# Reordering of independent work on three engines: the start-up square roots on ScalarE, the closing combine loop on VectorE, and the first modulation matmuls on TensorE

A Trainium2 kernel in raw Bass, reviewed for correctness before it was run.

## The reference

~~~python
import jax, jax.numpy as jnp
from jax import lax
import numpy as np
D_MODEL = 1024
BATCH = 1
SEQ = 512
DEPTH = 1
LRU_WIDTH = D_MODEL // 2
LRU_HEADS = 8
LRU_HEAD_DIM = LRU_WIDTH // LRU_HEADS
CONV_WIDTH = 4
LRU_C = 8.0
POOL_WIDTH = D_MODEL // 2
POOL_WINDOWS = (2, 4, 8, 16)
POOL_GROUPS = len(POOL_WINDOWS)
POOL_GROUP_DIM = POOL_WIDTH // POOL_GROUPS
MIX_WIDTH = LRU_WIDTH + POOL_WIDTH
IN_WIDTH = 2 * LRU_WIDTH + POOL_WIDTH
N_EXPERTS = 32
TOP_K = 4
D_EXPERT = D_MODEL
SWIGLU_LIMIT = 7.0
SWIGLU_ALPHA = 1.702
EXPERT_BLOCK = 256
NORM_EPS = 1e-6
kernel_name = "hybrid_rglru_pool_moe_adaln"
def rms_norm(x, g):
    x32 = x.astype(jnp.float32)
    y = x32 * lax.rsqrt(jnp.mean(x32 * x32, axis=-1, keepdims=True) + NORM_EPS)
    return (y * g.astype(jnp.float32)).astype(x.dtype)
def modulate(h, shift, scale):
    return h * (1.0 + scale[:, None, :]) + shift[:, None, :]
def causal_depthwise_conv(x, w, b):
    S = x.shape[1]
    xp = jnp.pad(x, ((0, 0), (CONV_WIDTH - 1, 0), (0, 0)))
    y = b
    for k in range(CONV_WIDTH):
        s0 = CONV_WIDTH - 1 - k
        y = y + xp[:, s0:s0 + S] * w[k]
    return y
def _lin_combine(e1, e2):
    a1, b1 = e1
    a2, b2 = e2
    return a1 * a2, a2 * b1 + b2
def rg_lru(x, gate_a_w, gate_a_b, gate_x_w, gate_x_b, lam):
    B, S, _ = x.shape
    xh = x.reshape(B, S, LRU_HEADS, LRU_HEAD_DIM)
    r = jax.nn.sigmoid(jnp.einsum('bshi,hij->bshj', xh, gate_a_w).reshape(B, S, LRU_WIDTH) + gate_a_b)
    i = jax.nn.sigmoid(jnp.einsum('bshi,hij->bshj', xh, gate_x_w).reshape(B, S, LRU_WIDTH) + gate_x_b)
    log_a = -LRU_C * r.astype(jnp.float32) * jax.nn.softplus(-lam.astype(jnp.float32))
    a = jnp.exp(log_a)
    mult = jnp.sqrt(-jnp.expm1(2.0 * log_a))
    bterm = mult * (i * x).astype(jnp.float32)
    _, h = lax.associative_scan(_lin_combine, (a, bterm), axis=1)
    return h.astype(x.dtype)
def causal_pool_mixer(x, pool_w, pool_b, pool_scale):
    B, S, C = x.shape
    x32 = x.astype(jnp.float32)
    cs = jnp.pad(jnp.cumsum(x32, axis=1), ((0, 0), (1, 0), (0, 0)))
    t = jnp.arange(S)
    outs = []
    for g, w in enumerate(POOL_WINDOWS):
        lo, hi = g * POOL_GROUP_DIM, (g + 1) * POOL_GROUP_DIM
        csg = cs[..., lo:hi]
        lagged = jnp.pad(csg[:, :S + 1 - w], ((0, 0), (w - 1, 0), (0, 0)))
        count = jnp.minimum(t + 1, w).astype(jnp.float32)[None, :, None]
        outs.append((csg[:, 1:] - lagged) / count - x32[..., lo:hi])
    p = jnp.concatenate(outs, axis=-1).reshape(B, S, POOL_GROUPS, POOL_GROUP_DIM)
    y = jnp.einsum('bsgc,gcd->bsgd', p, pool_w.astype(jnp.float32)).reshape(B, S, C) + pool_b
    return (y * pool_scale).astype(x.dtype)
def clamped_swiglu(u):
    glu = jnp.minimum(u[..., ::2], SWIGLU_LIMIT)
    lin = jnp.clip(u[..., 1::2], -SWIGLU_LIMIT, SWIGLU_LIMIT)
    return glu * jax.nn.sigmoid(SWIGLU_ALPHA * glu) * (lin + 1.0)
def moe_ffn(h, router_w, router_b, w1, b1, w2, b2):
    B, S, D = h.shape
    T = B * S
    ht = h.reshape(T, D)
    logits = (ht @ router_w + router_b).astype(jnp.float32)
    top_val, top_idx = lax.top_k(logits, TOP_K)
    gates = jax.nn.softmax(top_val, axis=-1)
    flat_e = top_idx.reshape(-1).astype(jnp.int32)
    flat_tok = jnp.arange(T * TOP_K, dtype=jnp.int32) // TOP_K
    flat_w = gates.reshape(-1)
    order = jnp.argsort(flat_e)
    sorted_e = flat_e[order]
    counts = jnp.bincount(flat_e, length=N_EXPERTS).astype(jnp.int32)
    starts = jnp.cumsum(counts) - counts
    padded = (counts + EXPERT_BLOCK - 1) // EXPERT_BLOCK * EXPERT_BLOCK
    pad_ends = jnp.cumsum(padded)
    pad_starts = pad_ends - padded
    rank = jnp.arange(T * TOP_K, dtype=jnp.int32) - starts[sorted_e]
    dest = pad_starts[sorted_e] + rank
    n_blocks = -(-(T * TOP_K) // EXPERT_BLOCK) + N_EXPERTS
    cap = n_blocks * EXPERT_BLOCK
    tok_buf = jnp.full((cap,), T, dtype=jnp.int32).at[dest].set(flat_tok[order])
    w_buf = jnp.zeros((cap,), jnp.float32).at[dest].set(flat_w[order])
    block_start = jnp.arange(n_blocks, dtype=jnp.int32) * EXPERT_BLOCK
    block_e = jnp.minimum(jnp.searchsorted(pad_ends, block_start, side='right'), N_EXPERTS - 1)
    h_pad = jnp.concatenate([ht, jnp.zeros((1, D), ht.dtype)], axis=0)
    def expert_block(args):
        idx, wt, e = args
        xb = h_pad[idx]
        u = xb @ w1[e] + b1[e]
        y = clamped_swiglu(u) @ w2[e] + b2[e]
        return y.astype(jnp.float32) * wt[:, None]
    y = lax.map(expert_block, (tok_buf.reshape(n_blocks, EXPERT_BLOCK),
                               w_buf.reshape(n_blocks, EXPERT_BLOCK), block_e))
    out = jnp.zeros((T + 1, D), jnp.float32).at[tok_buf].add(y.reshape(cap, D))[:T]
    return out.reshape(B, S, D).astype(h.dtype)
def setup_inputs(seed: int = 0) -> dict:
    key = jax.random.key(seed)
    ks = jax.random.split(key, 28)
    f32 = jnp.float32
    nrm = lambda k, shape, s: jax.random.normal(k, shape, f32) * s
    gain = lambda k: 1.0 + 0.05 * jax.random.normal(k, (DEPTH, D_MODEL), f32)
    u = jax.random.uniform(ks[13], (DEPTH, LRU_WIDTH), f32, minval=0.9, maxval=0.999)
    p = u ** (1.0 / LRU_C)
    lru_lambda = jnp.log(p) - jnp.log1p(-p)
    return {
        "x": nrm(ks[0], (BATCH, SEQ, D_MODEL), 1.0),
        "c": nrm(ks[1], (BATCH, D_MODEL), 1.0),
        "w_ada": nrm(ks[2], (DEPTH, D_MODEL, 6 * D_MODEL), D_MODEL ** -0.5),
        "b_ada": nrm(ks[3], (DEPTH, 6 * D_MODEL), 0.02),
        "norm_mix_pre": gain(ks[4]),
        "norm_mix_post": gain(ks[5]),
        "w_in": nrm(ks[6], (DEPTH, D_MODEL, IN_WIDTH), D_MODEL ** -0.5),
        "conv_w": nrm(ks[7], (DEPTH, CONV_WIDTH, LRU_WIDTH), CONV_WIDTH ** -0.5),
        "conv_b": nrm(ks[8], (DEPTH, LRU_WIDTH), 0.02),
        "gate_a_w": nrm(ks[9], (DEPTH, LRU_HEADS, LRU_HEAD_DIM, LRU_HEAD_DIM), LRU_HEAD_DIM ** -0.5),
        "gate_a_b": nrm(ks[10], (DEPTH, LRU_WIDTH), 0.02),
        "gate_x_w": nrm(ks[11], (DEPTH, LRU_HEADS, LRU_HEAD_DIM, LRU_HEAD_DIM), LRU_HEAD_DIM ** -0.5),
        "gate_x_b": nrm(ks[12], (DEPTH, LRU_WIDTH), 0.02),
        "lru_lambda": lru_lambda,
        "pool_w": nrm(ks[14], (DEPTH, POOL_GROUPS, POOL_GROUP_DIM, POOL_GROUP_DIM), POOL_GROUP_DIM ** -0.5),
        "pool_b": nrm(ks[15], (DEPTH, POOL_WIDTH), 0.02),
        "pool_scale": 1.0 + 0.05 * jax.random.normal(ks[16], (DEPTH, POOL_WIDTH), f32),
        "w_out": nrm(ks[17], (DEPTH, MIX_WIDTH, D_MODEL), MIX_WIDTH ** -0.5),
        "norm_ffn_pre": gain(ks[18]),
        "norm_ffn_post": gain(ks[19]),
        "router_w": nrm(ks[20], (DEPTH, D_MODEL, N_EXPERTS), D_MODEL ** -0.5),
        "router_b": nrm(ks[21], (DEPTH, N_EXPERTS), 0.01),
        "expert_w1": nrm(ks[22], (DEPTH, N_EXPERTS, D_MODEL, 2 * D_EXPERT), D_MODEL ** -0.5),
        "expert_b1": nrm(ks[23], (DEPTH, N_EXPERTS, 2 * D_EXPERT), 0.02),
        "expert_w2": nrm(ks[24], (DEPTH, N_EXPERTS, D_EXPERT, D_MODEL), D_EXPERT ** -0.5),
        "expert_b2": nrm(ks[25], (DEPTH, N_EXPERTS, D_MODEL), 0.02),
    }
def reference(x, c, w_ada, b_ada, norm_mix_pre, norm_mix_post, w_in, conv_w, conv_b,
              gate_a_w, gate_a_b, gate_x_w, gate_x_b, lru_lambda, pool_w, pool_b, pool_scale,
              w_out, norm_ffn_pre, norm_ffn_post, router_w, router_b,
              expert_w1, expert_b1, expert_w2, expert_b2):
    c_act = jax.nn.silu(c)
    for l in range(DEPTH):
        mod = c_act @ w_ada[l] + b_ada[l]
        shift_m, scale_m, gate_m, shift_f, scale_f, gate_f = jnp.split(mod, 6, axis=-1)
        h = modulate(rms_norm(x, norm_mix_pre[l]), shift_m, scale_m)
        u = h @ w_in[l]
        xa = u[..., :LRU_WIDTH]
        ga = u[..., LRU_WIDTH:2 * LRU_WIDTH]
        xb = u[..., 2 * LRU_WIDTH:]
        xa = causal_depthwise_conv(xa, conv_w[l], conv_b[l])
        ya = rg_lru(xa, gate_a_w[l], gate_a_b[l], gate_x_w[l], gate_x_b[l], lru_lambda[l]) * jax.nn.gelu(ga)
        yb = causal_pool_mixer(xb, pool_w[l], pool_b[l], pool_scale[l])
        mix = jnp.concatenate([ya, yb], axis=-1) @ w_out[l]
        x = x + gate_m[:, None, :] * rms_norm(mix, norm_mix_post[l])
        h = modulate(rms_norm(x, norm_ffn_pre[l]), shift_f, scale_f)
        f = moe_ffn(h, router_w[l], router_b[l], expert_w1[l], expert_b1[l], expert_w2[l], expert_b2[l])
        x = x + gate_f[:, None, :] * rms_norm(f, norm_ffn_post[l])
    return x
_drawn_inputs = setup_inputs
def setup_inputs(seed=0):
    import zlib
    import numpy as np
    out = dict(_drawn_inputs(seed))
    spreads = {}
    factors = {'gate_a_b': 5.559,
     'gate_x_b': 4.89,
     'pool_b': 3.29,
     'router_b': 3.249,
     'expert_b1': 5.988,
     'expert_b2': 8.0}
    for name, (base, spread) in spreads.items():
        noise = np.random.default_rng([zlib.crc32(name.encode()), seed]).standard_normal(out[name].shape)
        drawn = base * np.exp(spread * noise) if base else spread * noise
        out[name] = __import__('jax').numpy.asarray(drawn.astype(out[name].dtype))
    for name, factor in factors.items():
        out[name] = (out[name] * factor).astype(out[name].dtype)
    return out
~~~

## The kernel before

This version passed the check below.

Parts that the change does not touch are left out, as marked.

~~~python
import concourse.bass as bass
from concourse import mybir
from contextlib import ExitStack
def hybrid_layer(nc, x, c, w_ada, b_ada, norm_mix_pre, norm_mix_post, w_in, conv_w, conv_b, gate_a_w, gate_a_b,
                 gate_x_w, gate_x_b, lru_lambda, pool_w, pool_b, pool_scale, w_out, norm_ffn_pre, norm_ffn_post,
                 router_w, router_b, expert_w1, expert_b1, expert_w2, expert_b2, out):
    fp32, i32, u32 = mybir.dt.float32, mybir.dt.int32, mybir.dt.uint32
    ALU, ACT, AX = mybir.AluOpType, mybir.ActivationFunctionType, mybir.AxisListType
    P = 128
    T, D = x.shape[1], x.shape[2]
    TT = T // P
    KT = D // P
    E, F2 = expert_w1.shape[1], expert_w1.shape[3]
    F = F2 // 2
    TOPK = 4
    FT = w_in.shape[2] // P // 3
    CONV = conv_w.shape[1]
    LRU_C, EPS, LIMIT, ALPHA = 8.0, 1e-6, 7.0, 1.702
    J = 4
    H = 32
    QW = D // J
    QM = QW // P
    UW = F2 // J
    N2 = 2
    HW = D // N2
    YP = N2 * H
    STEPS_MAX = T * TOPK // (2 * H) + E
    NQ = 2 * STEPS_MAX + 4
    EMPTY = 1 << 20
    PADC, PADP = CONV - 1, 15
    h_rows = nc.dram_tensor("h_rows", (T * J, QW), fp32).ap()
    y_rows = nc.dram_tensor("y_rows", (T * TOPK * N2, HW), fp32).ap()
    h_store = h_rows.rearrange("(t j) c -> t (j c)", j=J)
    y_load = y_rows.rearrange("(t r) c -> t (r c)", r=TOPK * N2)
    w_ada_v = w_ada[0].rearrange("(k p) n -> p k n", p=P)
    w_in_v = w_in[0].rearrange("(k p) n -> p k n", p=P)
# ... lines 37 to 40 left out
    with ctx:
        def sb(name, shape, dt=fp32):
            return ctx.enter_context(nc.sbuf_tensor(name, shape, dt))
        def sem(name):
            return ctx.enter_context(nc.semaphore(name))
# ... lines 46 to 49 left out
        OV = sb("OV", [P, 6656])
# ... lines 51 to 53 left out
        ones = sb("ones", [P, P])
        gates = sb("gates", [P, TT, TOPK])
        src_cur = sb("src_cur", [P, 2], i32)
        dst_cur = [sb("dst_cur_a", [YP, 1], i32), sb("dst_cur_b", [YP, 1], i32)]
        stat = sb("stat", [P, 8, TT])
        router_bias = sb("router_bias", [P, E])
        def carver(area):
# ... lines 61 to 75 left out
        HALF = KT // 2
        A_lo, A_hi = flat(W1[:, 0, 0:HALF, :]), flat(W1[:, 0, HALF:KT, :])
        B_lo, B_hi = flat(W1[:, 1, 0:HALF, :]), flat(W1[:, 1, HALF:KT, :])
        ADA_RING, AK = 3, 2
# ... lines 80 to 110 left out
        B_HI = B_hi.shape[1]
# ... lines 112 to 114 left out
        TK = TT * TOPK
        take = carver(B_hi)
        slot_val = take(TK, NQ)
        hot_t = take(TK, P)
        hot_e = take(TT, TOPK, E)
        route_tmp = take(TK, E)
        catT = carver(OV)(KT, T)
# ... lines 122 to 140 left out
        tk_i = take(3, TK).bitcast(i32)
        top_d = take(TT, TOPK)
        top_e = take(TT, TOPK)
        idx_f = take(2, NQ)
        idx_e = take(NQ)
# ... lines 146 to 158 left out
        counts = OV[0:1, 6656 - 4 * E:6656].rearrange("p (a e) -> p a e", a=4).bitcast(i32)
        y_all = carver(flat(W1[:, 0, :, :]))(TT, TOPK, D)
        fin = carver(B_lo)(TT, D)
        fin_junk = carver(B_hi)(D)
        bank = [ctx.enter_context(nc.psum_tensor(f"bank{i}", [P, 512], fp32)) for i in range(8)]
        R = 4
# ... lines 165 to 194 left out
        c_sig_ok = sem("c_sig_ok")
        c_ok = sem("c_ok")
        lam_abs_ok = sem("lam_abs_ok")
        lam_exp_ok = sem("lam_exp_ok")
# ... lines 199 to 258 left out
        moe_done = sem("moe_done")
        y_in = sems("y_in", TT)
        y_first = sem("y_first")
        f_sum = sem("f_sum")
        f_sq = sem("f_sq")
        f_scaled = sem("f_scaled")
# ... lines 265 to 267 left out
        COL = {name: CONV * FT + n * FT for n, name in enumerate(
# ... lines 269 to 271 left out
        GELU = 2.0 * (2.0 / 3.141592653589793) ** 0.5
# ... lines 273 to 304 left out
        BIAS_INC = (J + N2) * 16
        @block.sync
        def _(sp):
# ... lines 308 to 318 left out
            PIECES = KT // AK
# ... lines 320 to 363 left out
            with sp.Fori(1, E // 2) as pair:
                for slot in range(2):
# ... lines 366 to 371 left out
                    with sp.If(load > 0):
                        s = sp.snap(step, min_val=0, max_val=STEPS_MAX)
                        n = sp.snap(full, min_val=0, max_val=STEPS_MAX)
                        for k in range(KT):
                            if k < 2:
                                for v in range(2):
                                    value = sp.snap(landed[v], min_val=16, max_val=16 * E)
                                    sp.wait_ge(w1_in[v][KT - 2 + k], value)
                                    apart(sp)
                            else:
                                value = sp.snap(landed[slot], min_val=16, max_val=16 * E)
                                sp.wait_ge(w1_in[slot][k - 2], value)
# ... lines 384 to 399 left out
            for i in range(TT):
                sp.dma_start(y_all[:, i, :, :].rearrange("p k d -> p (k d)"), y_load[i * P:(i + 1) * P, :])\
                    .then_inc(y_in[i], 16)
            for i in range(TT):
                sp.wait_ge(out_ok, i + 1)
                sp.dma_start(out[0, i * P:(i + 1) * P, :], fin[:, i, :]).then_inc(out_stored, 16)
            sp.wait_ge(out_stored, 16 * TT)
        @block.gpsimd
        def _(pool):
# ... lines 409 to 433 left out
            L = T + PADP
# ... lines 435 to 449 left out
            IMP = dict(allow_small_or_imprecise_dtypes=True)
            nc.gpsimd.iota(iota_q, [[1, NQ]], base=0, channel_multiplier=0, **IMP).then_inc(route_const, 1)
            nc.gpsimd.iota(iota_t, [[0, J], [1, H]], base=0, channel_multiplier=0, **IMP).then_inc(route_const, 1)
            nc.gpsimd.iota(iota_e, [[1, E]], base=0, channel_multiplier=0, **IMP).then_inc(route_const, 1)
            nc.gpsimd.iota(tok_no, [[P * TOPK, TT], [1, TOPK]], base=1, channel_multiplier=TOPK, **IMP)\
                .then_inc(route_const, 1)
            link(nc.gpsimd.memset(upper, 1.0))
# ... lines 457 to 474 left out
            def scatter(hf, n, step):
# ... lines 476 to 480 left out
                pool.indirect_dma_start(y_rows, bass.IndirectOffsetOnAxis(ap=dst_cur[hf][:, 0:1], axis=0), y_sb[hf], None,
                                        bounds_check=T * TOPK * N2 - 1, oob_is_err=False).then_inc(y_stored[hf], 16)
            NOTHING = NQ // 2 - 1
            for hf in range(2):
                nc.gpsimd.memset(y_sb[hf], 0.0).then_inc(y_ok[hf], 1)
            scatter(1, 0, NOTHING)
            gather(0)
            step, full = pool.alloc_register("pool_step"), pool.alloc_register("pool_full")
            before, before_halves = pool.alloc_register("pool_before"), pool.alloc_register("pool_before_halves")
            pool.reg_mov(step, 0)
            pool.reg_mov(full, 0)
            pool.reg_mov(before, NOTHING)
            pool.reg_mov(before_halves, 0)
            def scatter_before():
                s = pool.snap(step, min_val=0, max_val=STEPS_MAX)
                at = pool.snap(before, min_val=0, max_val=NOTHING)
                scatter(0, s, at)
                with pool.If(pool.snap(before_halves, min_val=0, max_val=T // H) > 1):
                    n = pool.snap(full, min_val=0, max_val=STEPS_MAX)
                    at = pool.snap(before, min_val=0, max_val=NOTHING)
                    scatter(1, n + 1, at)
                    pool.reg_add(full, full, 1)
            with pool.Fori(0, E) as e:
                n_steps = pool.value_load(counts[0:1, 0, bass.ds(e, 1)], min_val=0, max_val=T // (2 * H))
                n_halves = pool.value_load(counts[0:1, 1, bass.ds(e, 1)], min_val=0, max_val=T // H)
                with pool.If(n_steps > 0):
                    with pool.Fori(0, n_steps) as k:
                        s = pool.snap(step, min_val=0, max_val=STEPS_MAX)
                        pool.wait_ge(xT_ps, s + 1)
                        apart(pool)
                        gather(s + 1)
                        scatter_before()
                        pool.reg_mov(before, step)
                        pool.reg_mov(before_halves, n_halves - 2 * k)
                        pool.reg_add(step, step, 1)
                pool.nop()
            scatter_before()
            s = pool.snap(step, min_val=0, max_val=STEPS_MAX)
            n = pool.snap(full, min_val=0, max_val=STEPS_MAX)
            pool.wait_ge(y_stored[0], 16 * s + 16)
            pool.wait_ge(y_stored[1], 16 * n + 16)
            apart(pool)
            pool.drain().then_inc(moe_done, 1)
            for i in range(TT):
                pool.wait_ge(f_scaled, i + 1)
                nc.gpsimd.tensor_tensor(fin[:, i, :], fin[:, i, :], x1[:, i, :], ALU.add).then_inc(out_ok, 1)
        @block.scalar
        def _(act):
            link = linker(act, act_chain)
            vecs = [(0, conv_w[0].rearrange("k (f p) -> (k f) p", p=P))]
            at = CONV * FT
            for v in (conv_b, gate_a_b, gate_x_b, lru_lambda, pool_b, pool_scale):
                vecs.append((at, v[0].rearrange("(f p) -> f p", p=P)))
                at += FT
            vecs.append((at, c[0].rearrange("(k p) -> k p", p=P)))
            for at, v in vecs:
                act.dma_start(vec_rows[at:at + v.shape[0], :], v).then_inc(vec_in, 16)
            for i in range(TT):
                act.wait_ge(x_in[i], 16)
                nc.scalar.activation(hT[:, 2 * i:2 * i + 2, :].rearrange("p a b -> p (a b)"), x1[:, i, :], ACT.Square,
                                     accum_out=stat[:, 0, i:i + 1]).then_inc(x_sq, 1)
            roots = [0]
            def root(v):
                roots[0] += 1
                act.wait_ge(ms_ok, roots[0])
                nc.scalar.activation(v, v, ACT.Sqrt).then_inc(rms_ok, 1)
            act.wait_ge(cols_ok, 1)
            nc.scalar.activation(c_sig, c_col, ACT.Sigmoid).then_inc(c_sig_ok, 1)
            act.wait_ge(lam_abs_ok, 1)
            nc.scalar.activation(lru_c[:, 1, :], lru_c[:, 0, :], ACT.Exp, scale=-1.0).then_inc(lam_exp_ok, 1)
            for i in range(TT):
                root(stat[:, 1, i:i + 1])
            def take_out(what):
                n = number[what]
                act.wait_ge(prod, n + 1)
                return bank[n % R]
            act.wait_ge(mod_col_ok, 1)
            act.wait_ge(x_sq, TT)
            for k in range(KT):
                ps = take_out(("xT", k))
                nc.scalar.activation(hT[:, k, :], ps[:, :], ACT.Identity, bias=mod_col[:, 0, k // QM, k % QM:k % QM + 1],
                                     scale=mod_col[:, 1, k // QM, k % QM:k % QM + 1]).then_inc(evac, 1)
            for f in range(FT):
                ps = take_out(("xa", f))
                if f >= 2:
                    act.wait_ge(conv_ok, f - 1)
                nc.scalar.activation(xa_pad[:, f % 2, PADC:], ps[:, :], ACT.Copy).then_inc(evac, 1)
            act.wait_ge(pads_ok, 1)
            for f in range(FT):
                ps = take_out(("xb", f))
                if f >= 2:
                    act.wait_ge(pool_ok, f - 1)
                nc.scalar.activation(xb_pad[:, f % 2, PADP:], ps[:, :], ACT.Copy).then_inc(evac, 1)
            act.wait_ge(lru_c_ok, 1)
            for f in range(FT):
                ps = take_out(("r", f))
                if f:
                    act.wait_ge(lru_in, 3 * f)
                nc.scalar.activation(rgate, ps[:, :], ACT.Sigmoid, bias=col("gate_a_b", f)).then_inc(evac, 1)
                ps = take_out(("i", f))
                if f >= 2:
                    act.wait_ge(lru_ok, f - 1)
                nc.scalar.activation(igate[:, f % 2, :], ps[:, :], ACT.Sigmoid, bias=col("gate_x_b", f)).then_inc(evac, 1)
                act.wait_ge(evac, number["i", f] + 1)
                nc.scalar.activation(decay[:, f % 2, :], rgate, ACT.Exp, scale=lru_c[:, 5, f:f + 1]).then_inc(lru_in, 1)
                nc.scalar.activation(decay2[:, f % 2, :], rgate, ACT.Exp, scale=lru_c[:, 6, f:f + 1]).then_inc(lru_in, 1)
                nc.scalar.activation(tanh_m[:, f % 2, :], rgate, ACT.Tanh, scale=lru_c[:, 7, f:f + 1]).then_inc(lru_in, 1)
                act.wait_ge(m2_ok, f + 1)
                nc.scalar.activation(tanh_m[:, f % 2, :], tanh_m[:, f % 2, :], ACT.Sqrt).then_inc(root_ok, 1)
                ps = take_out(("ga", f))
                if f >= 2:
                    act.wait_ge(gel_ok, f - 1)
                nc.scalar.activation(ga[:, f % 2, :], ps[:, :], ACT.Copy).then_inc(evac, 1)
                if f >= 1:
                    act.wait_ge(gel_in, f)
                    nc.scalar.activation(gel, gel, ACT.Sigmoid, scale=GELU).then_inc(gel_sig, 1)
            act.wait_ge(gel_in, FT)
            nc.scalar.activation(gel, gel, ACT.Sigmoid, scale=GELU).then_inc(gel_sig, 1)
            for f in range(FT):
                ps = take_out(("pool", f))
                nc.scalar.activation(catT[:, FT + f, :], ps[:, :], ACT.Identity, bias=pool_pb[:, f:f + 1],
                                     scale=col("pool_scale", f)).then_inc(evac, 1)
            bc_to = [bc[:, 0, :], bc[:, 1, :], bc[:, 2, :], gate_f_bc[:, :]]
            act.wait_ge(gel_ok, FT)
            act.wait_ge(pool_ok, FT)
            for v in range(4):
                act.wait_ge(bc_ps, v + 1)
                for n in range(2):
                    nc.scalar.activation(bc_to[v][:, n * 512:(n + 1) * 512], bank[4 + 2 * (v % 2) + n][:, :], ACT.Copy)\
                        .then_inc(bc_ok, 1)
            def x1_square(i):
                act.wait_ge(x1_ok, i + 1)
                nc.scalar.activation(junk, x1[:, i, :], ACT.Square, accum_out=stat[:, 5, i:i + 1]).then_inc(x1_sq, 1)
                act.wait_ge(x1_sq, i + 1)
                root(stat[:, 6, i:i + 1])
            for what in order[number["mix", 0, 0]:]:
                ps = take_out(what)
                i = what[1]
                if what[0] == "mix":
                    n = what[2]
                    if i >= 2:
                        act.wait_ge(x1_ok, i - 1)
                    link(nc.scalar.activation(junk[:, 0:512], ps[:, :], ACT.Square, accum_out=stat[:, 2 + n, i:i + 1]))
                    nc.scalar.activation(mixb[:, i % 2, n * 512:(n + 1) * 512], ps[:, :], ACT.Copy).then_inc(evac, 1)
                    if n == 1:
                        root(stat[:, 4, i:i + 1])
                        if i == 0:
                            x1_square(i)
                elif what[0] == "hT":
# ... lines 630 to 632 left out
                    if n == 1 and i + 1 < TT:
                        x1_square(i + 1)
                else:
                    nc.scalar.activation(logits[:, i, :], ps[:, 0:E], ACT.Copy).then_inc(evac, 1)
            act.wait_ge(top_ok, 1)
# ... lines 638 to 689 left out
            for i in range(TT + 1):
                if i < TT:
                    act.wait_ge(y_in[i], 16)
                    nc.scalar.activation(fin[:, i, :], y_all[:, i, 0, :], ACT.Copy, scale=gates[:, i, 0:1])\
                        .then_inc(y_first, 1)
                if i == 0:
                    continue
                i -= 1
                act.wait_ge(f_sum, i + 1)
                nc.scalar.activation(fin_junk, fin[:, i, :], ACT.Square, accum_out=stat[:, 0, i:i + 1]).then_inc(f_sq, 1)
                act.wait_ge(f_sq, i + 1)
                root(stat[:, 1, i:i + 1])
        @block.vector
        def _(dve):
            link = linker(dve, dve_chain)
            TS, STT, TTo = nc.vector.tensor_scalar, nc.vector.scalar_tensor_tensor, nc.vector.tensor_tensor
            link(nc.vector.memset(xa_pad[:, :, 0:PADC], 0.0))
            rms_n = [0]
# ... lines 708 to 715 left out
            lam = cols[:, COL["lru_lambda"]:COL["lru_lambda"] + FT]
            STT(lru_c[:, 0, :], lam, -1.0, lam, ALU.mult, ALU.max).then_inc(lam_abs_ok, 1)
            dve.wait_ge(c_sig_ok, 1)
            link(TTo(c_sig, c_sig, c_col, ALU.mult))
            nc.vector.tensor_copy(c_rep, c_sig.unsqueeze(2).to_broadcast([P, KT, H])).then_inc(c_ok, 1)
            for i in range(TT):
                dve.wait_ge(x_sq, i + 1)
                rstd(stat[:, 1, i:i + 1], stat[:, 0, i:i + 1])
                TS(xn[:, i, :], x1[:, i, :], stat[:, 1, i:i + 1], None, ALU.mult).then_inc(xn_ok, 1)
            dve.wait_ge(lam_exp_ok, 1)
            z, q, q2, p = lru_c[:, 1, :], lru_c[:, 2, :], lru_c[:, 3, :], lru_c[:, 4, :]
# ... lines 727 to 731 left out
            for d in (13, 11, 9, 7, 5, 3):
                link(STT(p, p, 1.0 / d, q2, ALU.add, ALU.mult))
            link(STT(p, p, 1.0, q, ALU.add, ALU.mult))
            link(TS(q, lam, -1.0, 0.0, ALU.mult, ALU.max))
            link(STT(p, p, 2.0, q, ALU.mult, ALU.add))
            link(TS(lru_c[:, 5, :], p, -LRU_C, None, ALU.mult))
            link(TS(lru_c[:, 6, :], p, -2.0 * LRU_C, None, ALU.mult))
# ... lines 739 to 743 left out
            def mod_vector(v):
# ... lines 745 to 754 left out
                if v in (1, 4):
                    STT(row, row, 1.0, g, ALU.add, ALU.mult).then_inc(mod_row, 1)
                else:
                    TTo(row, row, g, ALU.mult).then_inc(mod_row, 1)
            mod_vector(0)
# ... lines 760 to 762 left out
            for v in range(2):
                for m in range(QM):
                    last = nc.vector.tensor_copy(mod_col[:, v, :, m], cT[:, v, m, :, 0])
                    if (v, m) == (1, QM - 1):
                        last.then_inc(mod_col_ok, 1)
                    else:
                        link(last)
            for f in range(FT):
                dve.wait_ge(evac, number["xa", f] + 1)
                y = conv_x[:, f, :]
                for k in range(CONV):
# ... lines 774 to 777 left out
                    elif k < CONV - 1:
                        link(STT(y, src, w, y, ALU.mult, ALU.add))
                    else:
                        STT(y, src, w, y, ALU.mult, ALU.add).then_inc(conv_ok, 1)
            dve.wait_ge(conv_ok, FT)
            def gelu_end(f):
# ... lines 784 to 786 left out
            for f in range(FT):
                mod_vector(2 + f)
                dve.wait_ge(lru_in, 3 * f + 3)
                th, b = tanh_m[:, f % 2, :], igate[:, f % 2, :]
                STT(th, decay2[:, f % 2, :], 1.0, th, ALU.add, ALU.mult).then_inc(m2_ok, 1)
                link(TTo(b, b, conv_x[:, f, :], ALU.mult))
                dve.wait_ge(root_ok, f + 1)
# ... lines 794 to 807 left out
            for i in range(TT):
                dve.wait_ge(evac, number["mix", i, 1] + 1)
                link(TTo(stat[:, 4, i:i + 1], stat[:, 2, i:i + 1], stat[:, 3, i:i + 1], ALU.add))
                rstd(stat[:, 4, i:i + 1], stat[:, 4, i:i + 1])
                if i == 0:
                    dve.wait_ge(bc_ok, 8)
                m = mixb[:, i % 2, :]
                link(STT(m, m, stat[:, 4, i:i + 1], bc[:, 0, :], ALU.mult, ALU.mult))
                TTo(x1[:, i, :], x1[:, i, :], m, ALU.add).then_inc(x1_ok, 1)
                dve.wait_ge(x1_ok, i + 1)
                dve.wait_ge(x1_sq, i + 1)
                rstd(stat[:, 6, i:i + 1], stat[:, 5, i:i + 1])
                if i >= 2:
                    dve.wait_ge(evac, number["hT", i - 2, 1] + 1)
                    dve.wait_ge(h_stored[i % 2], 16 * (i // 2))
                h = hn[:, i % 2, :]
                link(STT(h, x1[:, i, :], stat[:, 6, i:i + 1], bc[:, 2, :], ALU.mult, ALU.mult))
                TTo(h, h, bc[:, 1, :], ALU.add).then_inc(hn_ok, 1)
            dve.wait_ge(evac, number["logits", TT - 1] + 1)
# ... lines 827 to 835 left out
            for i in range(TT):
                link(nc.vector.max(top[:, i, :], logits[:, i, :]))
                link(nc.vector.max_index(top_i[:, i, :], top[:, i, :], logits[:, i, :]))
            link(nc.vector.tensor_copy(tk_f[:, 0, :].rearrange("p (i k) -> p i k", i=TT), top_i[:, :, 0:TOPK]))
            link(TTo(hot_e.rearrange("p i k e -> p (i k) e"), over(iota_e, 1, P, TK, E), over(tk_f[:, 0, :], 2, P, TK, E),
                     ALU.is_equal))
            link(TTo(sel, hot_e[:, :, 0, :], hot_e[:, :, 1, :], ALU.add))
            link(TTo(sel, sel, hot_e[:, :, 2, :], ALU.add))
            TTo(sel, sel, hot_e[:, :, 3, :], ALU.add).then_inc(sel_ok, 1)
            TTo(top_d, top[:, :, 0:TOPK], top[:, :, 0:1].to_broadcast([P, TT, TOPK]), ALU.subtract).then_inc(top_ok, 1)
            dve.wait_ge(top_exp, 1)
            link(nc.vector.reduce_sum(top_d[:, :, 0], top_e, axis=AX.X))
            link(nc.vector.reciprocal(top_d[:, :, 1], top_d[:, :, 0]))
            link(TTo(gates[:, :, :], top_e, top_d[:, :, 1:2].to_broadcast([P, TT, TOPK]), ALU.mult))
            dve.wait_ge(rank_ok, 1)
            link(TS(exp_i[:, 0, :], bank[5][:, 0:E], float(H - 1), None, ALU.add))
# ... lines 852 to 866 left out
            link(TTo(slot_e, bank[4][:, 0:TT * E].rearrange("p (i e) -> p i e", i=TT), over(exp_f[:, 3, :], 1, P, TT, E),
                     ALU.add))
            link(TTo(route_tmp.rearrange("p (i k) e -> p i k e", i=TT), hot_e, over(slot_e, 2, P, TT, TOPK, E), ALU.mult))
            link(nc.vector.reduce_sum(tk_f[:, 1, :], route_tmp, axis=AX.X))
            link(nc.vector.tensor_copy(tk_i[:, 0, :], tk_f[:, 1, :]))
            link(TS(tk_i[:, 1, :], tk_i[:, 0, :], 5, None, ALU.arith_shift_right))
            link(TS(tk_i[:, 2, :], tk_i[:, 0, :], H - 1, None, ALU.bitwise_and))
            link(nc.vector.tensor_copy(tk_f[:, 2:4, :], tk_i[:, 1:3, :]))
            link(TTo(hot_t, over(iota_t, 1, P, TK, P), over(tk_f[:, 3, :], 2, P, TK, P), ALU.is_equal))
            link(TTo(slot_val, over(iota_q, 1, P, TK, NQ), over(tk_f[:, 2, :], 2, P, TK, NQ), ALU.is_equal))
            TTo(slot_val, slot_val, over(tok_no, 2, P, TK, NQ), ALU.mult).then_inc(slots_ok, 1)
            dve.wait_ge(table_ok, 1)
            tab = bank[6][:, 0:NQ]
            link(TS(idx_n, tab, -1.0, None, ALU.add))
            link(TS(idx_e, tab, 0.0, float(EMPTY), ALU.is_equal, ALU.mult))
            link(TS(idx_n, idx_n, -TOPK, None, ALU.bitwise_and))
            link(TS(idx_f[:, 1, :], tab, float(N2), j_off[:, 1:2], ALU.mult, ALU.add))
            link(TS(idx_f[:, 0, :], idx_n, j_off[:, 0:1], None, ALU.add))
            TTo(idx.rearrange("p v s h -> p v (s h)"), idx_f, over(idx_e, 1, P, 2, NQ), ALU.add).then_inc(idx_ok, 1)
            dve.wait_ge(idx_ok, 1)
            def activate(hf, n, slot, bias_arrived):
                dve.wait_ge(bias_in[slot], bias_arrived)
                dve.wait_ge(u_ps[hf], n + 1)
                gate, lin = u_parts(hf)[:, :, 0], u_parts(hf)[:, :, 1]
                TTo(u_sb[:, hf, :], bank[hf][:, :], b1_bc[:, slot, :], ALU.add).then_inc(u_ok[hf], 1)
                dve.wait_ge(u_ok[hf], n + 1)
                TS(gate, gate, LIMIT, None, ALU.min).then_inc(glu_ok[hf], 1)
                TS(lin, lin, LIMIT, -LIMIT, ALU.min, ALU.max).then_inc(lin_ok[hf], 1)
                dve.wait_ge(lin_ok[hf], n + 1)
                STT(lin, lin, 1.0, gate, ALU.add, ALU.mult).then_inc(mul_ok[hf], 1)
                dve.wait_ge(mul_ok[hf], n + 1)
                dve.wait_ge(sig_ok[hf], n + 1)
                TTo(act_g[:, hf, :], lin, act_g[:, hf, :], ALU.mult).then_inc(act_ok[hf], 1)
            def finish(hf, n, slot):
                dve.wait_ge(y_ps[hf], n + 1)
                TTo(y_part[:, hf, :], bank[4 + hf][YP:2 * YP, :], b2_bc[:, slot, :], ALU.add).then_inc(y_part_ok[hf], 1)
                dve.wait_ge(y_part_ok[hf], n + 1)
                dve.wait_ge(y_stored[hf], 16 * n + 16)
                TTo(y_sb[hf], bank[4 + hf][0:YP, :], y_part[:, hf, :], ALU.add).then_inc(y_ok[hf], 1)
            dve.wait_ge(counts_ok, 4)
            step, full = dve.alloc_register("dve_step"), dve.alloc_register("dve_full")
            dve.reg_mov(step, 0)
            dve.reg_mov(full, 0)
            landed = [dve.alloc_register(f"dve_landed{v}") for v in range(2)]
            dve.reg_mov(landed[0], 0)
            dve.reg_mov(landed[1], 16)
            with dve.Fori(0, E // 2) as pair:
                for slot in range(2):
                    e = 2 * pair + slot
                    n_steps = dve.value_load(counts[0:1, 0, bass.ds(e, 1)], min_val=0, max_val=T // (2 * H))
                    n_halves = dve.value_load(counts[0:1, 1, bass.ds(e, 1)], min_val=0, max_val=T // H)
                    load = dve.value_load(counts[0:1, 3, bass.ds(e, 1)], min_val=0, max_val=16)
                    dve.reg_add(landed[slot], landed[slot], load)
                    bias_arrived = (J + N2) * dve.snap(landed[slot], min_val=16, max_val=16 * E)
                    with dve.If(n_steps > 0):
                        with dve.Fori(0, n_steps) as k:
                            s = dve.snap(step, min_val=0, max_val=STEPS_MAX)
                            n = dve.snap(full, min_val=0, max_val=STEPS_MAX)
                            activate(0, s, slot, bias_arrived)
                            with dve.If(2 * k + 1 < n_halves):
                                activate(1, n, slot, bias_arrived)
                            finish(0, s, slot)
                            with dve.If(2 * k + 1 < n_halves):
                                finish(1, n, slot)
                                dve.reg_add(full, full, 1)
                            dve.reg_add(step, step, 1)
                dve.nop()
            link2 = linker(dve, f_chain)
            for i in range(TT + 1):
                if i >= 1:
                    dve.wait_ge(f_sq, i)
                    rstd(stat[:, 1, i - 1:i], stat[:, 0, i - 1:i], link2)
                    f = fin[:, i - 1, :]
                    STT(f, f, stat[:, 1, i - 1:i], gate_f_bc[:, :], ALU.mult, ALU.mult).then_inc(f_scaled, 1)
                if i == TT:
                    break
                dve.wait_ge(y_first, i + 1)
                dve.wait_ge(y_in[i], 16)
                f = fin[:, i, :]
                for k in range(1, TOPK):
                    ins = STT(f, y_all[:, i, k, :], gates[:, i, k:k + 1], f, ALU.mult, ALU.add)
                    if k < TOPK - 1:
                        link2(ins)
                    else:
                        ins.then_inc(f_sum, 1)
        @block.tensor
        def _(pe):
            mm, tr = nc.tensor.matmul, nc.tensor.transpose
            pe.wait_ge(ident_ok, 2)
            pe.wait_ge(vec_in, 8 * 16)
            tr(bank[7][:, 0:48], vec_rows[0:48, :], ident[0:48, 0:48]).then_inc(vecT_ok, 1)
            def ready(what):
                n = number[what]
                if n >= R:
                    pe.wait_ge(evac, n - R + 1)
                return bank[n % R]
            def mod(v):
                if v == 1:
                    pe.wait_ge(cols_ok, 1)
                if v >= 2:
                    pe.wait_ge(mod_row, v - 1)
                for kk in range(KT // AK):
                    n = v * (KT // AK) + kk
                    pe.wait_ge(ada_in[n % ADA_RING], 16 * (n // ADA_RING + 1))
                    for k in range(AK):
                        for j in range(J):
                            last = mm(bank[6 + v % 2][H * j:H * j + H, 0:QW], c_rep[:, kk * AK + k, :],
                                      ada_ring[:, n % ADA_RING, k, QW * j:QW * j + QW],
                                      start=(kk == 0 and k == 0), stop=(kk == KT // AK - 1 and k == AK - 1))
                    last.then_inc(ada_used, 1)
            pe.wait_ge(xn_ok, TT)
            for k in range(R):
                ps = ready(("xT", k))
                for i in range(TT):
                    last = tr(ps[:, i * P:(i + 1) * P], xn[:, i, k * P:(k + 1) * P], ident[:, :])
                last.then_inc(prod, 1)
            pe.wait_ge(c_ok, 1)
            mod(0)
            mod(1)
            pe.wait_ge(mod_row, 2)
            for v in range(2):
                for m in range(QM):
                    at = (v * QM + m) * P
                    last = tr(bank[5][:, at:at + P], ada_rows[:, v, m * P:(m + 1) * P], ident[:, :])
            last.then_inc(mod_colT, 1)
            for k in range(R, KT):
                ps = ready(("xT", k))
                for i in range(TT):
                    last = tr(ps[:, i * P:(i + 1) * P], xn[:, i, k * P:(k + 1) * P], ident[:, :])
                last.then_inc(prod, 1)
            pe.wait_ge(evac, KT)
            def u_part(name, slot, count):
                pe.wait_ge(win_in[slot], 16 * count)
                for f in range(FT):
                    ps = ready((name, f))
                    for k in range(KT):
                        last = mm(ps[:, :], win_ring[:, slot, k, f * P:(f + 1) * P], hT[:, k, :], start=(k == 0),
                                  stop=(k == KT - 1))
                    last.then_inc(prod, 1)
                    yield f
            for _ in u_part("xa", 0, 1):
                pass
            for _ in u_part("xb", 1, 1):
                pass
            pe.wait_ge(bd_in, 4 * 16)
            ga_parts = u_part("ga", 0, 2)
            for f in range(FT):
                mod(2 + f)
                pe.wait_ge(conv_ok, f + 1)
                for n, name in enumerate(("r", "i")):
                    ps = ready((name, f))
                    mm(ps[:, :], gate_bd[:, n, f, :], conv_x[:, f, :], start=True, stop=True).then_inc(prod, 1)
                next(ga_parts)
            pe.wait_ge(pool_in, 16)
            for g in range(FT):
                pe.wait_ge(pool_ok, g + 1)
                ps = ready(("pool", g))
                mm(ps[:, :], pool_sb[:, g, :], catT[:, FT + g, :], start=True, stop=True).then_inc(prod, 1)
            pe.wait_ge(mod_row, 6)
            for v in range(4):
                if v >= 2:
                    pe.wait_ge(bc_ok, 2 * v - 2)
                for j in range(J):
                    last = mm(bank[4 + 2 * (v % 2) + j // 2][:, (j % 2) * QW:(j % 2 + 1) * QW],
                              ident[:, H * j:H * j + 1].to_broadcast([P, P]), ada_rows[:, 2 + v, :], start=True, stop=True)
                last.then_inc(bc_ps, 1)
            pe.wait_ge(wout_in, 16)
            pe.wait_ge(gel_ok, FT)
            pe.wait_ge(evac, number["pool", FT - 1] + 1)
            pe.wait_ge(router_in, 32)
            for what in order[number["mix", 0, 0]:]:
                i = what[1]
                if what[0] == "hT":
                    pe.wait_ge(hn_ok, i + 1)
                if what[0] == "logits":
                    pe.wait_ge(evac, number["hT", i, 1] + 1)
                ps = ready(what)
                if what[0] == "mix":
                    n = what[2]
                    for k in range(KT):
                        last = mm(ps[:, :], catT[:, k, i * P:(i + 1) * P], W2[:, k, n * 512:(n + 1) * 512],
                                  start=(k == 0), stop=(k == KT - 1))
                elif what[0] == "hT":
                    for k in range(HALF):
                        col_at = (what[2] * HALF + k) * P
                        last = tr(ps[:, k * P:(k + 1) * P], hn[:, i % 2, col_at:col_at + P], ident[:, :])
                else:
                    for k in range(KT):
                        last = mm(ps[:, 0:E], h2T[:, i % 2, k, :], router_sb[:, k, :], start=(k == 0), stop=(k == KT - 1))
# ... lines 1056 to 1059 left out
            for i in range(TT):
                for b in range(i + 1):
                    mm(bank[4][:, i * E:(i + 1) * E], upper if b == i else ones[:, :], sel[:, b, :], start=(b == 0),
                       stop=(b == i))
            for i in range(TT):
# ... lines 1065 to 1079 left out
            def up(halves, slot, arrived):
                lag = LAG if len(halves) == 2 else 0
                for at in range(KT + lag):
                    for hf in halves:
# ... lines 1084 to 1117 left out
            LAG = 3
# ... lines 1119 to 1126 left out
            for v in range(3):
                pe.reg_mov(landed[v], 16 if v == 1 else 0)
            halves = pe.alloc_register("pe_halves")
            counts_row = counts[:, 1:3, :].rearrange("p a e -> p (a e)")
# ... lines 1131 to 1178 left out
_INS = ["x", "c", "w_ada", "b_ada", "norm_mix_pre", "norm_mix_post", "w_in", "conv_w", "conv_b", "gate_a_w", "gate_a_b",
        "gate_x_w", "gate_x_b", "lru_lambda", "pool_w", "pool_b", "pool_scale", "w_out", "norm_ffn_pre",
        "norm_ffn_post", "router_w", "router_b", "expert_w1", "expert_b1", "expert_w2", "expert_b2"]
def kernel(**inputs):
# ... lines 1183 to 1188 left out
    for name in _INS:
        a = _np.ascontiguousarray(inputs[name])
        arrays[f"in_{name}"] = a
        args.append(nc.dram_tensor(f"in_{name}", a.shape, _mybir.dt.from_np(a.dtype), kind="ExternalInput").ap())
    out = nc.dram_tensor("out_0", arrays["in_x"].shape, _mybir.dt.float32, kind="ExternalOutput").ap()
# ... lines 1194 to 1197 left out
~~~

## The change

The change shortens waits at both ends of the layer without altering any arithmetic. ScalarE serves the four RMS square roots before the lambda exponential, so the normalised rows are ready sooner. TensorE runs the first adaLN modulation product while the normalisation is still under way, instead of after the first transposes. In the closing loop VectorE sums the expert outputs of tile i before it finishes the norm of tile i-1, so that work overlaps ScalarE's square.

~~~diff
--- before.py
+++ after.py
@@ -545,12 +545,12 @@
                 act.wait_ge(ms_ok, roots[0])
                 nc.scalar.activation(v, v, ACT.Sqrt).then_inc(rms_ok, 1)
             act.wait_ge(cols_ok, 1)
             nc.scalar.activation(c_sig, c_col, ACT.Sigmoid).then_inc(c_sig_ok, 1)
+            for i in range(TT):
+                root(stat[:, 1, i:i + 1])
             act.wait_ge(lam_abs_ok, 1)
             nc.scalar.activation(lru_c[:, 1, :], lru_c[:, 0, :], ACT.Exp, scale=-1.0).then_inc(lam_exp_ok, 1)
-            for i in range(TT):
-                root(stat[:, 1, i:i + 1])
             def take_out(what):
                 n = number[what]
                 act.wait_ge(prod, n + 1)
                 return bank[n % R]
@@ -932,24 +932,23 @@
                             dve.reg_add(step, step, 1)
                 dve.nop()
             link2 = linker(dve, f_chain)
             for i in range(TT + 1):
+                if i < TT:
+                    dve.wait_ge(y_first, i + 1)
+                    dve.wait_ge(y_in[i], 16)
+                    f = fin[:, i, :]
+                    for k in range(1, TOPK):
+                        ins = STT(f, y_all[:, i, k, :], gates[:, i, k:k + 1], f, ALU.mult, ALU.add)
+                        if k < TOPK - 1:
+                            link2(ins)
+                        else:
+                            ins.then_inc(f_sum, 1)
                 if i >= 1:
                     dve.wait_ge(f_sq, i)
                     rstd(stat[:, 1, i - 1:i], stat[:, 0, i - 1:i], link2)
                     f = fin[:, i - 1, :]
                     STT(f, f, stat[:, 1, i - 1:i], gate_f_bc[:, :], ALU.mult, ALU.mult).then_inc(f_scaled, 1)
-                if i == TT:
-                    break
-                dve.wait_ge(y_first, i + 1)
-                dve.wait_ge(y_in[i], 16)
-                f = fin[:, i, :]
-                for k in range(1, TOPK):
-                    ins = STT(f, y_all[:, i, k, :], gates[:, i, k:k + 1], f, ALU.mult, ALU.add)
-                    if k < TOPK - 1:
-                        link2(ins)
-                    else:
-                        ins.then_inc(f_sum, 1)
         @block.tensor
         def _(pe):
             mm, tr = nc.tensor.matmul, nc.tensor.transpose
             pe.wait_ge(ident_ok, 2)
@@ -973,16 +972,16 @@
                             last = mm(bank[6 + v % 2][H * j:H * j + H, 0:QW], c_rep[:, kk * AK + k, :],
                                       ada_ring[:, n % ADA_RING, k, QW * j:QW * j + QW],
                                       start=(kk == 0 and k == 0), stop=(kk == KT // AK - 1 and k == AK - 1))
                     last.then_inc(ada_used, 1)
+            pe.wait_ge(c_ok, 1)
+            mod(0)
             pe.wait_ge(xn_ok, TT)
             for k in range(R):
                 ps = ready(("xT", k))
                 for i in range(TT):
                     last = tr(ps[:, i * P:(i + 1) * P], xn[:, i, k * P:(k + 1) * P], ident[:, :])
                 last.then_inc(prod, 1)
-            pe.wait_ge(c_ok, 1)
-            mod(0)
             mod(1)
             pe.wait_ge(mod_row, 2)
             for v in range(2):
                 for m in range(QM):
~~~

## The check

The check is the build for the chip, then a run in the instruction-level simulator with its race detector on. The run must end, and the outputs must be finite and agree with the reference within bounds. The ways it can end:

A. it passes
B. a data race: two accesses to the same memory (SBUF, PSUM or DRAM) that nothing orders, a PSUM bank conflict among them
C. a semaphore race: a wait that different increments can meet, or an increment or clear that is not ordered with a wait and can change what the wait sees
D. deadlock or hang: instructions wait on each other for ever, whether the build finds the cycle, the simulator stops, or the run times out
E. NaN or inf turns up in an output or on the way
F. wrong values: finite, but they differ from the reference by more than the check allows
G. a read of memory that was never written or still holds another tile's data, or an access out of bounds
H. the build refuses the kernel: no space, an operand or instruction that the hardware rules do not allow, or a check of the builder such as low-precision accumulation
I. the chip stops the program with an error

## The review, before the run

**TensorE, `mod(0)` ahead of `xn_ok`.** This part deserves the least trust, because `ada_used` now rises earlier and some of its waiters are in omitted lines.

- Inputs: `mod(0)` reads `c_rep`, ordered by `pe.wait_ge(c_ok, 1)`, which moved with it. It reads `ada_ring`, ordered by the `ada_in` wait inside `mod`.
- Output: it writes `bank[6]`. The earlier `vec_rows` transpose uses `bank[7]`, the xT transposes use banks 0 to 3 (`R = 4`), and the `mod_colT` transposes use bank 5. No visible earlier user of bank 6 exists. `mod(1)` still waits on `cols_ok` before it writes bank 7, and `mod(2)` still waits on `mod_row` before it reuses bank 6.
- Deadlock: `c_ok` needs `c_sig_ok`, then `cols_ok`, then `vecT_ok`, which is TensorE's first transpose. None of these needs `xn` or xT. `mod(0)` eats four ring pieces (`KT // AK` = 4) from a ring of three. Piece 3 should need one `ada_used`, which the first piece of `mod(0)` gives. A cycle would need SP to wait on xT's `prod` before piece 3.
- The evacuations of xT cannot be what SP waits on. They come after `mod_col_ok`, so they already followed both `mod(0)` and `mod(1)`.
- Lost implication: `ada_used >= 1..4` used to imply that xT 0 to 3 had been read out of `xn`. Code that relied on this would have to overwrite part of `xn` before xT 4 to 7. Those transposes still read the other columns of every `xn` tile after `mod(1)`. The first three pieces fill all ring slots without any `ada_used`, so the ring itself cannot depend on it.
- VectorE reaches `mod_vector(0)` only after its own `xn` loop, so `mod_row` still implies `xn`.
- The xT `prod` order and the bank rotation are unchanged.

**ScalarE, roots before the lambda exponential.**

- `root` is called in the same order, so `roots[0]` still matches `ms_ok`; the exponential is not a root.
- VectorE issues `lam_abs_ok`, waits `c_sig_ok`, writes `c_rep`, then runs four `rstd` calls. Only afterwards does it wait `lam_exp_ok`.
- ScalarE now does the sigmoid, four roots, then the exponential. Each root needs only VectorE work placed before the `lam_exp_ok` wait, so there is no cycle.
- `lru_c[:, 1, :]` is still written after `lam_abs_ok` and read after `lam_exp_ok`.

**VectorE closing loop, TT = 4.**

- Trip 0: waits `y_first` 1, sums tile 0, gives `f_sum` 1.
- Trip 1: waits `y_first` 2. ScalarE's trip 1 makes that copy before it waits for `f_sum` 1. VectorE sums tile 1 and then waits `f_sq` 1, which needs only `f_sum` 1.
- Trip 2: waits `y_first` 3. ScalarE must first finish the root of tile 0, whose `ms_ok` came from VectorE's trip 1.
- Trip 3 repeats this. Trip 4 skips the sum and finishes tile 3, as ScalarE's last trip does. Totals are four each of `y_first`, `f_sum`, `f_sq` and `f_scaled`.
- `f_sum` can now stand at 2 while ScalarE waits for 1. All increments come from VectorE in order, so `>= 1` still implies that tile 0 is summed.
- The last STT of tile i has no `link2` wait. Its next VectorE reader is the scaling in trip i+1, behind `dve.wait_ge(f_sq, i)`. That chain passes through ScalarE's `f_sum` wait, so the read is ordered. The `rstd` that follows at once touches only `stat` columns of tile i-1.
- `f` is reassigned to `fin[:, i - 1, :]` before scaling, so the right tile is scaled.
- GpSimd adds `x1` after `f_scaled`, on a different tile from the one being summed.
- The `f_chain` count follows emission order, so moving the block only renumbers it.

**Rest.** Shapes, dtypes, allocation and operand rules are unchanged. Each matmul's start and stop flags are the same. The k-order of each sum is the same, so the numerics are identical.

Chances: A 0.92, B 0.03, C 0.01, D 0.02, E 0.003, F 0.01, G 0.003, H 0.003, I 0.001.

Forecast: A

## The result

The version passed the check.

## Which parts matter

Each of these was run through the same check:

- the change without its part at lines 936 to 936 (from `if i >= 1:`) of the kernel before: deadlocked ("DeadlockException: Deadlock detected! / simulate(): machine quiescent with 23 timeline(s) still parked — deadlock: /   core 0 I-1451: parked on DeviceAcquire { device: Engine { engine: Activation, component: WAIT_STAGE }, role: OTHER, parts: DeviceParts { mask: 65535, mode: 0 } }")
- the change without its part at lines 941 to 951 (from `if i == TT:`) of the kernel before: failed with a data race ("RaceCondition: Single-core race (core 0) / READ(W1) without proper synchronization with prior op WRITE(W1) which is DVE instruction #751, but this READ is only synchronized with DVE instructions through #750. / Prior Instruction I-2162 : DVE TensorScalarPtr wait:S[f_chain]>=2 out=[dt.float32@W1_set+16384:[[32768, 128], [1, 1024]]] in=[dt.float32@W1_set+3072:[[32768, 128], [1, 1024]], dt.float32@gates_set+3:[[16, 128], [1, 1]], dt.float32@W1_set+16384:[[32768, 128], [1, 1024]]] op0=AluOpType.mult reverse0=False op1=AluOpType.add reverse1=False apply_trans")
- the change without its part at lines 977 to 977 (from `pe.wait_ge(xn_ok, TT)`) of the kernel before: deadlocked ("DeadlockException: Deadlock detected! / simulate(): machine quiescent with 44 timeline(s) still parked — deadlock: /   core 0 I-1006: parked on SemWait { wait: SyncWait { sync_type: semaphore, id: 131, ant_name: Some("mod_col_ok"), wait_mode: sem_ge_imm, wait_value: Some(1), wait_reg: None }, receive_overhead_ns: 4 }")

## Why

**Closing loop on VectorE.** This is the riskiest place. The last sum of a tile carries `ins.then_inc(f_sum, 1)` and not `link2`, so VectorE does not wait for it directly before its next access to the same tile. The new order is safe because that next access is the scaling one trip later, behind `dve.wait_ge(f_sq, i)`. ScalarE posts `f_sq` only after its own `act.wait_ge(f_sum, i + 1)`.

The run that kept lines 941 to 951 shows what that path is worth. Each tile was then summed twice in one trip, and the race detector stopped the run.

- The printed prior write reads `W1_set+3072` and `gates_set+3`. These are 3 × 1024 elements into `y_all` and gate 3, so it is tile 0 with k = 3.
- It waits for `f_chain` at 2, after the two linked sums. That makes it the last sum of the new block in trip 0.
- The next VectorE read of that tile in code order is the k = 1 sum of the retained block, in the same trip. The print does not include the reader. However, ScalarE's square waits for `f_sum`, so it would have been ordered.

**Waits in the same loop.** On ScalarE, trip 1 issues the copy of tile 1 before it waits for `f_sum` 1. VectorE's trip 1 waits for `y_first` 2 first and then for `f_sq` 1, so neither blocks the other.

Had ScalarE placed the copy after the root, VectorE would wait at `y_first` 2. ScalarE would be held in the root of tile 0, whose `ms_ok` comes from a `rstd` that VectorE places after that wait. That is a cycle (not run).

The run without the inserted block (line 936) deadlocked. No sum was left in the loop, so `f_sum` never rose. In code order ScalarE's trip 1 then waits for `f_sum` 1, and VectorE's trip 1 waits for the `f_sq` that ScalarE would post after it. The print names only the Activation engine's wait stage.

**`mod(0)` on TensorE.** `pe.wait_ge(c_ok, 1)` moved together with `mod(0)`, so `c_rep` is still written before it is read. `c_ok` depends on `cols_ok` and, by way of lines left out, on `vecT_ok`, which TensorE's first transpose posts earlier. It does not depend on `xn_ok`. `mod(0)` writes `bank[6]`, while the xT products use banks 0 to 3. Moving `mod(0)` without its `c_ok` wait would leave the `c_rep` read unordered (not run).

The run without the insertion at line 977 had no `mod(0)` at all, and it deadlocked. The printed instruction was parked on `mod_col_ok` at 1, which ScalarE waits for. VectorE posts that only after `mod_vector(0)`, and TensorE's transposes that feed it come after `pe.wait_ge(mod_row, 2)`. The print does not show where TensorE and VectorE stood.

**Roots before the exponential on ScalarE.** `root` is called in the same sequence, so `roots[0]` still matches `ms_ok`. On VectorE the four `rstd` calls stand before `dve.wait_ge(lam_exp_ok, 1)`, so the later exponential blocks none of them. If that wait stood above the `rstd` loop, VectorE would wait for an exponential that ScalarE places after roots needing those `rstd` calls (not run).

**What is not settled.** The two deadlock runs each removed one half of a move, so the work was simply missing. They show that the halves belong together, not how much slack the new order has. No run isolates the ScalarE swap. The SP refill of `ada_ring` and the bodies of `linker` and `rstd` are left out. For those, the passing run is the evidence.

## On a chip

The pass says nothing about whether the new order is faster. The Trainium skill's "ScalarE: Activation LUTs" prices each switch between activation table sets at about 2.7 µs, and the swap changes the order of `Sqrt` and `Exp`, which that page puts in different sets. No timing of either version is shown.

## The review in hindsight

The forecast was right. The step that the runs test most directly was the remark that "The last STT of tile i has no `link2` wait", followed by the proof that the next read is behind `dve.wait_ge(f_sq, i)`. The run that summed each tile twice raced on exactly that unlinked write, so the review had found an ordering on which the loop depends.

The review put the least trust in `mod(0)`. Its check there was sound: `c_ok` moved along, bank 6 has no visible earlier user, and `c_ok` does not depend on `xn`. The SP side of the ring was inferred and marked as such ("should need one `ada_used`"), and the pass shows that no cycle formed there.

The claim that moving the block only renumbers `f_chain` rests on the omitted `linker`. The printed wait for `f_chain` at 2 fits it. No real flaw appears.

## What to carry to other kernels

When blocks of one engine's loop are reordered, find each instruction that signals another engine and that its own engine's next access does not wait for directly. Then name the round trip that orders the next access to the same bytes. The Trainium skill's "VectorE: DVE Perf Modes" says that program order alone does not make a same-engine read after write safe, and the double-sum run shows the race detector enforcing it. For every moved wait, place its poster in code order on the other engine and check that the poster does not stand behind something the waiter posts later.
